# TensorE expert loop of the MoE section: two experts per trip, with the step bookkeeping for the other engines

A Trainium2 kernel in raw Bass, reviewed for correctness before it was run.

## The reference

~~~python
import math
import jax, jax.numpy as jnp
from jax import lax
import numpy as np
D_MODEL = 1024
BATCH = 1
SEQ = 256
DEPTH = 2
N_A_LAYERS = DEPTH // 2
N_B_LAYERS = DEPTH - N_A_LAYERS
N_DENSE_LAYERS = (DEPTH + 1) // 2
N_MOE_LAYERS = DEPTH // 2
N_META = 16
RG_BLOCK_WIDTH = 128
D_RNN = (4 * D_MODEL // 3) // RG_BLOCK_WIDTH * RG_BLOCK_WIDTH
N_RG_BLOCKS = D_RNN // RG_BLOCK_WIDTH
CONV_WIDTH = 4
RG_C = 8.0
N_HEADS = D_MODEL // 64
QK_NOPE = 64
QK_ROPE = 32
V_HEAD = 64
KV_LORA = D_MODEL // 4
Q_LORA = 3 * D_MODEL // 8
ROPE_THETA = 10000.0
Q_BLOCK = 128
D_FF = 3 * D_MODEL
N_EXPERTS = 8
TOP_K = 2
E_FF = 7 * D_MODEL // 2
RMS_EPS = 1e-6
kernel_name = "yoco_rglru_mla_moe_hybrid"
def rms_norm(x, gain):
    xf = x.astype(jnp.float32)
    y = xf * lax.rsqrt(jnp.mean(xf * xf, axis=-1, keepdims=True) + RMS_EPS) * gain.astype(jnp.float32)
    return y.astype(x.dtype)
def rope_tables(t_len):
    pos = jnp.arange(t_len, dtype=jnp.float32)
    inv = ROPE_THETA ** (-jnp.arange(0, QK_ROPE, 2, dtype=jnp.float32) / QK_ROPE)
    ang = pos[:, None] * inv[None, :]
    return jnp.cos(ang), jnp.sin(ang)
def apply_rope(x, cos, sin):
    xf = x.astype(jnp.float32)
    x1, x2 = jnp.split(xf, 2, axis=-1)
    out = jnp.concatenate([x1 * cos - x2 * sin, x2 * cos + x1 * sin], axis=-1)
    return out.astype(x.dtype)
def _lru_combine(e1, e2):
    a1, b1 = e1
    a2, b2 = e2
    return a1 * a2, a2 * b1 + b2
def rglru_block(u, w_in, conv_w, conv_b, ga_w, ga_b, gx_w, gx_b, lam, w_out):
    b, t, _ = u.shape
    y, xr = jnp.split(u @ w_in, 2, axis=-1)
    xp = jnp.pad(xr, ((0, 0), (CONV_WIDTH - 1, 0), (0, 0)))
    xc = conv_b + sum(xp[:, k:k + t] * conv_w[k] for k in range(CONV_WIDTH))
    xb = xc.reshape(b, t, N_RG_BLOCKS, RG_BLOCK_WIDTH)
    r = jax.nn.sigmoid(jnp.einsum('btnc,ncd->btnd', xb, ga_w).reshape(b, t, D_RNN) + ga_b)
    ig = jax.nn.sigmoid(jnp.einsum('btnc,ncd->btnd', xb, gx_w).reshape(b, t, D_RNN) + gx_b)
    log_a = -RG_C * r.astype(jnp.float32) * jax.nn.softplus(-lam.astype(jnp.float32))
    a = jnp.exp(log_a)
    bx = jnp.sqrt(-jnp.expm1(2.0 * log_a)) * (ig * xc).astype(jnp.float32)
    _, hs = lax.associative_scan(_lru_combine, (a, bx), axis=1)
    return (jax.nn.gelu(y) * hs.astype(u.dtype)) @ w_out
def shared_latent_kv(h, kv_norm, w_dkv, latent_norm, w_ukv, cos, sin):
    b, t, _ = h.shape
    u = rms_norm(h, kv_norm)
    ckv, k_rope = jnp.split(u @ w_dkv, [KV_LORA], axis=-1)
    ckv = rms_norm(ckv, latent_norm)
    kv = (ckv @ w_ukv).reshape(b, t, N_HEADS, QK_NOPE + V_HEAD)
    k_nope, v = jnp.split(kv, [QK_NOPE], axis=-1)
    k_rope = apply_rope(k_rope, cos, sin)
    return k_nope, k_rope, v
def mla_block(u, k_nope, k_rope, v, w_dq, q_norm, w_uq, w_o, cos, sin):
    b, t, _ = u.shape
    cq = rms_norm(u @ w_dq, q_norm)
    q = (cq @ w_uq).reshape(b, t, N_HEADS, QK_NOPE + QK_ROPE)
    q_nope, q_rope = jnp.split(q, [QK_NOPE], axis=-1)
    q_rope = apply_rope(q_rope, cos[:, None, :], sin[:, None, :])
    n_blk = -(-t // Q_BLOCK)
    pad = n_blk * Q_BLOCK - t
    padt = lambda z: jnp.pad(z, [(0, 0), (0, pad)] + [(0, 0)] * (z.ndim - 2))
    q_nope, q_rope, kn, kr, vv = padt(q_nope), padt(q_rope), padt(k_nope), padt(k_rope), padt(v)
    scale = (QK_NOPE + QK_ROPE) ** -0.5
    neg = jnp.finfo(jnp.float32).min
    outs = []
    for blk in range(n_blk):
        s0, e = blk * Q_BLOCK, (blk + 1) * Q_BLOCK
        s = (jnp.einsum('bqhd,bkhd->bhqk', q_nope[:, s0:e], kn[:, :e])
             + jnp.einsum('bqhr,bkr->bhqk', q_rope[:, s0:e], kr[:, :e])).astype(jnp.float32) * scale
        mask = jnp.arange(s0, e)[:, None] >= jnp.arange(e)[None, :]
        p = jax.nn.softmax(jnp.where(mask, s, neg), axis=-1).astype(vv.dtype)
        outs.append(jnp.einsum('bhqk,bkhd->bqhd', p, vv[:, :e]))
    o = jnp.concatenate(outs, axis=1)[:, :t].reshape(b, t, N_HEADS * V_HEAD)
    return o @ w_o
def swiglu(u, w_gate_up, w_down):
    g, up = jnp.split(u @ w_gate_up, 2, axis=-1)
    return (jax.nn.silu(g) * up) @ w_down
def moe_swiglu(u, router_w, router_b, w_gate_up, w_down):
    b, t, d = u.shape
    tok = u.reshape(b * t, d)
    logits = (tok @ router_w).astype(jnp.float32) + router_b.astype(jnp.float32)
    probs = jax.nn.softmax(logits, axis=-1)
    top_p, top_i = lax.top_k(probs, TOP_K)
    top_p = top_p / jnp.sum(top_p, axis=-1, keepdims=True)
    gate = jnp.sum(jax.nn.one_hot(top_i, N_EXPERTS, dtype=jnp.float32) * top_p[..., None], axis=1)
    y = jnp.zeros_like(tok)
    for ex in range(N_EXPERTS):
        y = y + gate[:, ex:ex + 1].astype(tok.dtype) * swiglu(tok, w_gate_up[ex], w_down[ex])
    return y.reshape(b, t, d)
def setup_inputs(seed: int = 0) -> dict:
    key = jax.random.key(seed)
    ks = iter(jax.random.split(key, 48))
    nrm = lambda shape, fan_in: jax.random.normal(next(ks), shape, jnp.float32) * (fan_in ** -0.5)
    gain = lambda shape: 1.0 + 0.02 * jax.random.normal(next(ks), shape, jnp.float32)
    small = lambda shape, s=0.02: s * jax.random.normal(next(ks), shape, jnp.float32)
    na, nb, nd, nm = N_A_LAYERS, N_B_LAYERS, N_DENSE_LAYERS, N_MOE_LAYERS
    a_c = jax.random.uniform(next(ks), (na, D_RNN), jnp.float32, 0.9, 0.999)
    a_base = a_c ** (1.0 / RG_C)
    lam = jnp.log(a_base) - jnp.log1p(-a_base)
    return {
        "x": jax.random.normal(next(ks), (BATCH, SEQ, D_MODEL), jnp.float32),
        "meta_tokens": jax.random.normal(next(ks), (N_META, D_MODEL), jnp.float32),
        "a_pre_norm": gain((na, D_MODEL)),
        "a_w_in": nrm((na, D_MODEL, 2 * D_RNN), D_MODEL),
        "a_conv_w": nrm((na, CONV_WIDTH, D_RNN), CONV_WIDTH),
        "a_conv_b": small((na, D_RNN)),
        "a_gate_a_w": nrm((na, N_RG_BLOCKS, RG_BLOCK_WIDTH, RG_BLOCK_WIDTH), RG_BLOCK_WIDTH),
        "a_gate_a_b": small((na, D_RNN)),
        "a_gate_x_w": nrm((na, N_RG_BLOCKS, RG_BLOCK_WIDTH, RG_BLOCK_WIDTH), RG_BLOCK_WIDTH),
        "a_gate_x_b": small((na, D_RNN)),
        "a_lambda": lam,
        "a_w_out": nrm((na, D_RNN, D_MODEL), D_RNN),
        "a_post_norm": gain((na, D_MODEL)),
        "kv_norm": gain((D_MODEL,)),
        "kv_w_dkv": nrm((D_MODEL, KV_LORA + QK_ROPE), D_MODEL),
        "kv_latent_norm": gain((KV_LORA,)),
        "kv_w_ukv": nrm((KV_LORA, N_HEADS * (QK_NOPE + V_HEAD)), KV_LORA),
        "b_pre_norm": gain((nb, D_MODEL)),
        "b_w_dq": nrm((nb, D_MODEL, Q_LORA), D_MODEL),
        "b_q_norm": gain((nb, Q_LORA)),
        "b_w_uq": nrm((nb, Q_LORA, N_HEADS * (QK_NOPE + QK_ROPE)), Q_LORA),
        "b_w_o": nrm((nb, N_HEADS * V_HEAD, D_MODEL), N_HEADS * V_HEAD),
        "b_post_norm": gain((nb, D_MODEL)),
        "f_pre_norm": gain((nd, D_MODEL)),
        "f_w_gate_up": nrm((nd, D_MODEL, 2 * D_FF), D_MODEL),
        "f_w_down": nrm((nd, D_FF, D_MODEL), D_FF),
        "f_post_norm": gain((nd, D_MODEL)),
        "m_pre_norm": gain((nm, D_MODEL)),
        "m_router_w": nrm((nm, D_MODEL, N_EXPERTS), D_MODEL),
        "m_router_b": small((nm, N_EXPERTS), 0.01),
        "m_w_gate_up": nrm((nm, N_EXPERTS, D_MODEL, 2 * E_FF), D_MODEL),
        "m_w_down": nrm((nm, N_EXPERTS, E_FF, D_MODEL), E_FF),
        "m_post_norm": gain((nm, D_MODEL)),
    }
def reference(x, meta_tokens,
              a_pre_norm, a_w_in, a_conv_w, a_conv_b, a_gate_a_w, a_gate_a_b, a_gate_x_w, a_gate_x_b,
              a_lambda, a_w_out, a_post_norm,
              kv_norm, kv_w_dkv, kv_latent_norm, kv_w_ukv,
              b_pre_norm, b_w_dq, b_q_norm, b_w_uq, b_w_o, b_post_norm,
              f_pre_norm, f_w_gate_up, f_w_down, f_post_norm,
              m_pre_norm, m_router_w, m_router_b, m_w_gate_up, m_w_down, m_post_norm):
    b = x.shape[0]
    h = jnp.concatenate([jnp.broadcast_to(meta_tokens.astype(x.dtype)[None], (b, N_META, x.shape[2])), x], axis=1)
    t = h.shape[1]
    cos, sin = rope_tables(t)
    k_nope = k_rope = v = None
    for layer in range(DEPTH):
        if layer < N_A_LAYERS:
            i = layer
            mix = rglru_block(rms_norm(h, a_pre_norm[i]), a_w_in[i], a_conv_w[i], a_conv_b[i],
                              a_gate_a_w[i], a_gate_a_b[i], a_gate_x_w[i], a_gate_x_b[i],
                              a_lambda[i], a_w_out[i])
            h = h + rms_norm(mix, a_post_norm[i])
        else:
            if layer == N_A_LAYERS:
                k_nope, k_rope, v = shared_latent_kv(h, kv_norm, kv_w_dkv, kv_latent_norm, kv_w_ukv, cos, sin)
            i = layer - N_A_LAYERS
            mix = mla_block(rms_norm(h, b_pre_norm[i]), k_nope, k_rope, v,
                            b_w_dq[i], b_q_norm[i], b_w_uq[i], b_w_o[i], cos, sin)
            h = h + rms_norm(mix, b_post_norm[i])
        j = layer // 2
        if layer % 2 == 0:
            ff = swiglu(rms_norm(h, f_pre_norm[j]), f_w_gate_up[j], f_w_down[j])
            h = h + rms_norm(ff, f_post_norm[j])
        else:
            ff = moe_swiglu(rms_norm(h, m_pre_norm[j]), m_router_w[j], m_router_b[j], m_w_gate_up[j], m_w_down[j])
            h = h + rms_norm(ff, m_post_norm[j])
    return h[:, N_META:]
_drawn_inputs = setup_inputs
def setup_inputs(seed=0):
    import zlib
    import numpy as np
    out = dict(_drawn_inputs(seed))
    spreads = {}
    factors = {'a_gate_a_b': 4.531, 'b_q_norm': 8.0, 'm_post_norm': 6.145}
    for name, (base, spread) in spreads.items():
        noise = np.random.default_rng([zlib.crc32(name.encode()), seed]).standard_normal(out[name].shape)
        drawn = base * np.exp(spread * noise) if base else spread * noise
        out[name] = __import__('jax').numpy.asarray(drawn.astype(out[name].dtype))
    for name, factor in factors.items():
        out[name] = (out[name] * factor).astype(out[name].dtype)
    return out
~~~

## The kernel before

This version passed the check below.

Parts that the change does not touch are left out, as marked.

~~~python
from contextlib import ExitStack
import numpy as np
import concourse.bass as bass
from concourse import mybir
ALU = mybir.AluOpType
ACT = mybir.ActivationFunctionType
F32 = mybir.dt.float32
F32R = mybir.dt.float32r
I32 = mybir.dt.int32
AX_X = mybir.AxisListType.X
P = 128
D = 1024
KD = D // P
META, SEQ = 16, 256
T = META + SEQ
XB = [(0, 128), (128, 128), (256, 16)]
TB = [(META, 128), (META + 128, 128)]
NB = len(TB)
KB = [(0, META)] + TB
KX = META + P + META + P
SW = 448
ALL, REAL = slice(0, T), slice(META, T)
RNN = 1280
RB = RNN // P
HB = RB // 2
CONV = 4
HEADS, NOPE, ROPE, VD = 16, 64, 32, 64
QK = NOPE + ROPE
LORA, QLORA = 256, 384
KL, KQ = LORA // P, QLORA // P
FF = 3072
KF = FF // P
NE, TOPK = 8, 2
EF = 3584
NT = 512
KE = EF // P
CAP = 96
ROUNDS = -(-SEQ // CAP)
GROUP = 32
NG = CAP // GROUP
EPS = 1e-6
CHUNK = 2048
FIRST_PIECE = 13
RAW, SPLIT = 6, 3
LAG = 3
BANKS = 6
PARAM = {}
# ... lines 48 to 53 left out
NPARAM = _n
CONST = {}
_n = 0
for _name, _w in (("ident", P), ("ones", P), ("tri", P), ("iota", P), ("valid", NB), ("expert", 3 * NE),
                  ("mask0", META + 128), ("mask1", T), ("cos", T), ("sin", T)):
    CONST[_name] = (_n, _n + _w)
    _n += _w
NCONST = _n
# ... lines 62 to 75 left out
PLAN = chunk_plan()
CH = {(name, j): n for n, (name, j, _) in enumerate(PLAN)}
NC0 = len(PLAN)
PAIRED = CH[("dqr", 0)]
def landings(n):
    return n // RAW + 1 + (n >= PAIRED and n % RAW == PAIRED % RAW)
SECTIONS = ((0, 512), (2048, 384))
PLACE = {(n, g): divmod(NG * n + g, 4) for n in range(4) for g in range(NG)}
# ... lines 84 to 89 left out
EPLAN = expert_chunks()
EC = len(EPLAN)
RING = 14 * CHUNK
WORDS = [4 * SECTIONS[u][1] if kind != "down" else CHUNK for kind, u, _ in EPLAN]
OFFSET = [sum(WORDS[:c]) % RING for c in range(EC)]
LANDINGS = EC // 2
GATE_END, UP_END = (7, 23), (15, 31)
DOWN = 4 * KD
# ... lines 98 to 103 left out
TURNED = ((), (0, 1, 2), (3, 4, 5), (6, 7))
QUERIES = [[] for _ in range(HEADS)]
# ... lines 106 to 134 left out
TILES = tile_plan()
TN = {(name, j): n for n, (name, j, _) in enumerate(TILES)}
EMPTIED = [sum(x[2] == TILES[n][2] for x in TILES[:n + 1]) for n in range(len(TILES))]
NORMS = [("a", KD), ("ao", KD), ("f", KD), ("fo", KD), ("b", KD), ("ckv", KL), ("cq", KQ), ("bo", KD)]
NORM = {name: i for i, (name, _) in enumerate(NORMS)}
PARTS = [("a", KD), ("f", KD), ("kv", KD), ("b", KD), ("ckv", KL), ("cq", KQ), ("o", KD)]
PART = {name: sum(k for _, k in PARTS[:i]) for i, (name, _) in enumerate(PARTS)}
NORMED = {name: n - PART["ckv"] for name, n in PART.items()}
WIDE = {"cq": REAL, "bo": REAL}
SLOTS = ROUNDS * NE * CAP
XZ = -(-(SLOTS + CAP) // P)
YZ = -(-(SLOTS + CAP - NE * CAP) // P)
ZEROED = 16 * (XZ + YZ)
DECAYS = [(0, 0, 3), (0, 3, 5), (1, 5, 8), (1, 8, RB)]
GELUS = [(0, 4), (4, 6), (6, 8), (8, RB)]
ADDED = {name: (i + 1) * (KD - 2) for i, name in enumerate(("ao", "f", "fo", "b", "bo"))}
RES = {"ao": 0, "fo": KD, "bo": 2 * KD}
SQ = {"f": 0, "b": KD, "m": 2 * KD}
# ... lines 153 to 177 left out
def yoco_kernel(nc, w, params, consts, gain_rows, x_tok, out):
    with ExitStack() as ctx:
        def sb(name, shape, dt=F32, stack=None):
            return (stack or ctx).enter_context(nc.sbuf_tensor(name, shape, dt))
        def sem(name):
            return ctx.enter_context(nc.semaphore(name))
# ... lines 184 to 189 left out
        banks = [ctx.enter_context(nc.psum_tensor(f"bank{i}", [P, 512], F32)) for i in range(8)]
# ... lines 191 to 210 left out
        sq = mix_sq[:, KD:2 * KD, :]
        with ExitStack() as ph:
            x_norm = sb("x_norm", [P, 3, D], stack=ph)
        with ExitStack() as ph:
            xr_gy = sb("xr_gy", [P, RB, T + CONV - 1], stack=ph)
            xc = sb("xc", [P, RB, T], stack=ph)
# ... lines 217 to 222 left out
        th = (mix_sq[:, RB:RB + HB, :], th_b[:, :, :])
        with ExitStack() as ph:
            f_silu = sb("f_silu", [P, 2, T], stack=ph)
            f_h = sb("f_h", [P, 4, T], stack=ph)
            hid_hi = sb("hid_hi", [P, KF, T], F32R, stack=ph)
            hid_lo = sb("hid_lo", [P, KF, T], F32R, stack=ph)
            blank = sb("blank", [P, D // 4], stack=ph)
        with ExitStack() as ph:
            qT_odd = sb("qT_odd", [QK, 4, SEQ], stack=ph)
        with ExitStack() as ph:
            ckv = sb("ckv", [P, KL, T], stack=ph)
            ckv_hi = sb("ckv_hi", [P, KL, KX], F32R, stack=ph)
# ... lines 235 to 237 left out
            cq_lo = sb("cq_lo", [P, KQ, T], F32R, stack=ph)
            with ExitStack() as ph2:
                ub_hi = sb("ub_hi", [P, KD, T], F32R, stack=ph2)
                ub_lo = sb("ub_lo", [P, KD, T], F32R, stack=ph2)
# ... lines 242 to 253 left out
        SC = [(0, META, META + P), (META + P + 16, 0, KX)]
# ... lines 255 to 272 left out
        x_slots = nc.dram_tensor("x_slots", (XZ * P, D), F32, kind="Internal").ap()
        y_slots = nc.dram_tensor("y_slots", (NE * CAP + YZ * P, D), F32, kind="Internal").ap()
# ... lines 275 to 324 left out
        FIRST = PLAN[0][2] // 2
# ... lines 326 to 361 left out
        CASTS = {8: (0, 0), 9: (0, 1), 11: (1, 0), 12: (1, 1), 14: (2, 0), 15: (2, 1)}
        LOWS = {10: (0, 0), 11: (0, 1), 13: (1, 0), 14: (1, 1), 16: (2, 0), 17: (2, 1)}
        step = {}
        block = ctx.enter_context(nc.Block())
        @block.tensor
        def _(pe):
            count = [0]
            def mark(ins, *keys):
                ins.then_inc(pe_done, 1)
                count[0] += 1
                for key in keys:
                    step[key] = count[0]
            def bank_of(name, j):
                n = TN[(name, j)]
# ... lines 376 to 404 left out
            def sum_added(name, at=ALL):
                pe.wait_ge(sq_added, ADDED[name])
                nc.tensor.matmul(banks[6 + NORM[name] % 2][:, at], ones, sq[:, 0, at], start=True, stop=False)
            def sum_taken(name):
                sum_added(name)
# ... lines 410 to 422 left out
            for _ in range(7):
                nc.tensor.matmul(banks[7][:, 0:256], warm[:, 0:P], warm[:, P:], start=True, stop=True)
            pe.wait_ge(in_ident, 16)
            for b in range(3):
# ... lines 427 to 434 left out
            def gates(half):
                wa, wx = chunk("ga", half), chunk("gx", half)
                for m in range(half * HB, half * HB + HB):
                    pe.wait_ge(xc_lo_done, m + 1)
                    for name, wc, key in (("r", wa, "ga"), ("i", wx, "gx")):
                        ps = bank_of(name, m)
                        last = product(ps[:, 0:T], [x[:, m % HB, :] for x in wc], (xc_hi[:, m, :], xc_lo[:, m, :]), True, True)
                        mark(last, ("tile", TN[(name, m)]),
                             *([("chunk", CH[(key, half)])] if m % HB == HB - 1 else []))
# ... lines 444 to 471 left out
            def keep_busy(n, bank=6):
                for _ in range(n):
                    nc.tensor.matmul(banks[bank][:, :], ident, con[:, 0:NT], start=True, stop=True)
            pe.wait_ge(in_const, 16)
            for m in range(KD):
# ... lines 477 to 546 left out
            def scores(h):
                ps = bank_of("s", h)
                for b in range(NB):
                    c, k0, kn = SC[b]
                    last = nc.tensor.matmul(ps[:, c:c + kn], qT[h // 4 % 2][:, h % 4, P * b:P * b + P], kT[:, h, k0:k0 + kn],
                                            start=True, stop=True)
                mark(last, ("tile", TN[("s", h)]))
            def turn_probs(h):
                pe.wait_ge(prob_done, h + 1)
                ps = bank_of("pt", h)
                p = s_sb[:, h % 4, :]
                for i, c in enumerate((0, SC[1][0] + META, SC[1][0] + META + P + META, P)):
                    last = nc.tensor.transpose(ps[:, P * i:P * i + P], p[:, c:c + P], ident)
                mark(last, ("tile", TN[("pt", h)]))
            def weigh_pair(h):
                ps = banks[6 + h // 2 % 2]
                if h >= 4:
                    pe.wait_ge(act_lo, PART["o"] + h // 2 - 1)
                pe.wait_ge(emptied["A"], EMPTIED[TN[("pt", h + 1)]])
                two = [(ps[VD * i:VD * i + VD, :], pT[:, (h + i) % 4, :], slice(VD * (h + i), VD * (h + i) + VD)) for i in range(2)]
                for o, p, c in two:
                    nc.tensor.matmul(o[:, 0:2 * P], v_tok[:, 0, c], p[:, 0:2 * P], start=True, stop=False)
                for o, p, c in two:
                    nc.tensor.matmul(o[:, P:2 * P], v_tok[:, 1, c], p[:, 2 * P:3 * P], start=False, stop=False)
                for b in range(NB):
                    for o, p, c in two:
                        last = nc.tensor.matmul(o[:, P * b:P * b + P], v_meta[:, b, c], p[:, 3 * P:4 * P], start=False,
                                                stop=(b == 1))
                mark(last, ("weighed", h), ("weighed", h + 1))
            pe.wait_ge(act_lo, PART["cq"] + KQ)
            def queries(g, parts=(0, 1, 2, 3)):
                wc = chunk("uq", g)
                for i in parts:
                    name, m = (("qn", 2 * g), ("qn", 2 * g + 1), ("qro", g), ("qsw", g))[i]
                    columns_tile(name, m, wc, P * i, (cq_hi, cq_lo), KQ, P, *([("chunk", CH[("uq", g)])] if i == 3 else []),
                                 at=REAL)
            queries(0)
            queries(1, (0, 1))
            for h in range(HEADS):
                g = h // 4
                if h % 4 == 0:
                    pe.wait_ge(emptied["A"], EMPTIED[TN[("qn", 2 * g + 1)]])
                    pe.wait_ge(qrope_done, g + 1)
                    pe.wait_ge(krope_copied, 3)
                scores(h)
                for group, part in QUERIES[h]:
                    queries(group, (part,))
                if h >= LAG:
                    turn_probs(h - LAG)
                if h >= LAG + 3 and (h - LAG) % 2 == 1:
                    weigh_pair(h - LAG - 3)
            for h in range(HEADS - LAG, HEADS):
                turn_probs(h)
                if (h - HEADS) % 2 == 1:
                    weigh_pair(h - 3)
            weigh_pair(HEADS - 2)
            for j in range(4):
                wc = chunk("b_out", j)
                for m in (2 * j, 2 * j + 1):
                    columns_tile("b_out", m, wc, P * (m % 2), u, KD, P, *([("chunk", CH[("b_out", j)])] if m % 2 else []),
                                 need=None if m else "o", at=REAL)
            sum_added("bo", REAL)
            sum_emptied("bo", "b_out", KD - 1, sq[:, KD - 1, REAL])
            pe.wait_ge(gw_done, 1)
            keep_busy(4, 4)
            zeros = cn("mask1")[:, 0:NB * NE]
            nc.tensor.matmul(banks[6][:, 0:NB * NE], ones, zeros, start=True, stop=False)
            for k in range(KD):
                pe.wait_ge(res_done, RES["bo"] + k + 1)
                for b, (t0, n) in enumerate(TB):
                    last = nc.tensor.transpose(banks[2 * b + k // 4][:, P * (k % 4):P * (k % 4) + P],
                                               hT[:, k, t0:t0 + n], ident)
                    if k % 4 == 3:
                        mark(last, ("h_tok", b, k // 4))
                for b, (t0, n) in enumerate(TB):
                    nc.tensor.matmul(banks[6][:, NE * b:NE * b + NE], hT[:, k, t0:t0 + n], gw[:, k, :],
                                     start=False, stop=False)
            last = nc.tensor.matmul(banks[6][:, 0:NB * NE], ones, zeros, start=False, stop=True)
            mark(last, "logits")
            keep_busy(2, 4)
            pe.wait_ge(assigned, 1)
            a = rt[:, 0, :]
            nc.tensor.matmul(banks[7][:, 0:NB * NE], cn("tri"), a, start=True, stop=False)
            mark(nc.tensor.matmul(banks[7][:, NE:NB * NE], ones, a[:, 0:NE], start=False, stop=True), "positions")
            nc.tensor.matmul(banks[6][:, 0:NE], ones, a[:, 0:NE], start=True, stop=False)
            mark(nc.tensor.matmul(banks[6][:, 0:NE], ones, a[:, NE:NB * NE], start=False, stop=True), "totals")
            pe.wait_ge(u_done, 2 * NB)
            pe.wait_ge(sel_done, 1)
            for k in range(KD):
                for b in range(NB):
                    last = nc.tensor.matmul(banks[4 + k // 4][:, CAP * (k % 4):CAP * (k % 4) + CAP],
                                            u_tok[:, b, P * k:P * k + P], sel[:, b, :], start=(b == 0), stop=(b == NB - 1))
                if k % 4 == 3:
                    mark(last, ("first_x", k // 4))
            pe.wait_ge(sel_end_done, 1)
            for b in range(NB):
                last = nc.tensor.transpose(banks[6][0:CAP, P * b:P * b + P], sel_end[:, b, :], ident)
            mark(last, "last_turned")
            pe.wait_ge(h_tok_done, 2 * NB)
            pe.wait_ge(rounds_ready, 1)
            rounds = pe.value_load(rounds_i[0:1, 0:1], min_val=1, max_val=ROUNDS)
            base = step["loop"] = count[0]
            def expert(it):
                def emark(ins, *keys):
                    mark(ins, *(("e",) + key for key in keys))
                def landed_chunk(c):
                    pe.wait_ge(ring_landed[c % LANDINGS], it * 32 + 16 * (c // LANDINGS + 1))
                    return ring[:, OFFSET[c]:OFFSET[c] + WORDS[c]]
                def strip(q, t, width):
                    return banks[q][GROUP * t:GROUP * t + GROUP, 0:width]
                def group(g):
                    return slice(GROUP * g, GROUP * g + GROUP)
                def turn(u, q):
                    pe.wait_ge(eh_done, it * 2 * NG + (NG * u + q + 1))
                    if u == 0 and q == 0:
                        pe.wait_ge(selT_done, 1)
                        pe.wait_ge(y_left, it + 1)
                        pe.wait_ge(y_right, it * 3 + 3)
                    if u == 0 and q == 2:
                        pe.wait_ge(eT_by_act, it * 4 + 1)
                    parts = SECTIONS[u][1] // P
                    for i in range(parts):
                        last = nc.tensor.transpose(banks[(6 + q % 2) if u == 0 else q][:, P * i:P * i + P],
                                                   e_h[:, q, bass.ds(i, P, step=parts)], ident)
                    emark(last, ("turned", u, q))
                def turn_x(half):
                    for f in range(4):
                        c = NT * half + P * f
                        last = nc.tensor.transpose(banks[3 + half][:, CAP * f:CAP * f + CAP], x_rows[0:CAP, c:c + P],
                                                   ident[0:CAP, 0:CAP])
                    emark(last, ("x", half))
                def weigh(q, t, block, g, n, w, start, stop):
                    u, tile, i = block
                    bank, at = PLACE[(tile, g)]
                    return nc.tensor.matmul(strip(q, t, NT), eT[u][:, bank, P * i + GROUP * at:P * i + GROUP * at + GROUP],
                                            w[:, n, :], start=start, stop=stop)
                for c, (kind, u, part) in enumerate(EPLAN):
                    w = landed_chunk(c)
                    if kind != "down":
                        if c == 0:
                            pe.wait_ge(x_by_act, it * 4 + 4)
                            pe.wait_ge(x_by_dve, it * 4 + 4)
                        if c == GATE_END[1] - 7:
                            pe.wait_ge(silu_done, it * 2 * NG + NG)
                        if c == UP_END[1] - 7:
                            pe.wait_ge(eh_done, it * 2 * NG + NG)
                        width = SECTIONS[u][1]
                        for n in range(4):
                            for g in range(NG):
                                q, t = PLACE[(n, g)]
                                last = nc.tensor.matmul(strip(q + 3 * (kind == "up"), t, width), x_T[:, part, group(g)],
                                                        w[:, width * n:width * n + width],
                                                        start=(part == 0), stop=(part == KD - 1))
                    else:
                        d = c - DOWN
                        if d == 0:
                            pe.wait_ge(eT_by_act, it * 4 + 2)
                            pe.wait_ge(eT_by_dve, it * 2 + 1)
                        if d == 8:
                            pe.wait_ge(eT_by_act, it * 4 + 4)
                            pe.wait_ge(eT_by_dve, it * 2 + 2)
                        rows2 = w.rearrange("p (r n c) -> p r n c", r=2, n=2)
                        start, stop = d == 0, c == EC - 1
                        for r, block in enumerate(part):
                            for t, (g, n) in enumerate(((0, 0), (1, 0), (2, 0), (0, 1))):
                                weigh(6, t, (u, *block), g, n, rows2[:, r], start and r == 0, stop and r == 1)
                        for r, block in enumerate(part):
                            for g in (1, 2):
                                last = weigh(7, 2 * r + g - 1, (u, *block), g, 1, rows2[:, r], start, stop)
                    emark(last, ("chunk", c))
                    if c == GATE_END[1] - 6:
                        turn(0, 0)
                        turn(0, 1)
                    if c == GATE_END[1] - 4:
                        turn(0, 2)
                    if c == DOWN + 1:
                        for q in range(NG):
                            turn(1, q)
                    if c == DOWN + 6:
                        pe.wait_ge(x_landed, it * 16 + 16)
                        for half in range(2):
                            turn_x(half)
            with pe.Fori(0, rounds) as r:
                with nc.Fori(0, NE, engines=(mybir.EngineType.PE,), hint_back_edge=True) as e:
                    expert(r * NE + e)
            step["per_expert"] = count[0] - base
            last_it = rounds * NE
            for n in range(2):
                if n == 0:
                    pe.wait_ge(y_left, last_it + 1)
                else:
                    pe.wait_ge(y_right, last_it * 3 + 3)
                for b in range(NB):
                    mark(nc.tensor.matmul(banks[2 * n + b][:, :], selT[0:CAP, b, :], y_exp[0:CAP, NT * n:NT * n + NT],
                                          start=True, stop=True), ("last_scattered", 2 * n + b))
        def at(eng, *key):
            eng.wait_ge(pe_done, step[key if len(key) > 1 else key[0]])
        def at_tile(eng, name, j):
            at(eng, "tile", TN[(name, j)])
            return banks[TN[(name, j)] % BANKS]
        def at_expert(eng, it, *key):
            eng.wait_ge(pe_done, it * step["per_expert"] + step[("e",) + key])
        def at_final(eng, rounds, *key):
            eng.wait_ge(pe_done, rounds * (NE * step["per_expert"]) + (step[key if len(key) > 1 else key[0]] - step["per_expert"]))
        def slot_free(eng, n):
            if n >= SPLIT:
                at(eng, "chunk", n - SPLIT)
        @block.sync
        def _(sp):
            for b, (t0, n) in enumerate(XB):
                sp.dma_start(x_in[0:n, b, :], x_tok[t0:t0 + n, :]).then_inc(in_x[b], 16)
            sp.dma_start(par[:], params).then_inc(in_par, 16)
            sp.dma_start(con[:, 0:2 * P], consts[:, 0:2 * P]).then_inc(in_ident, 16)
            for n, (name, j, cols) in enumerate(PLAN):
                if n == RAW:
                    sp.dma_start(con[:, 2 * P:], consts[:, 2 * P:]).then_inc(in_const, 16)
                if n >= RAW:
                    sp.wait_ge(lo_done, n - RAW + 1)
                src = source(name, j)
                if name == "dqr":
                    rope = raw[n % RAW][:, KD * P:cols].rearrange("p (k n) -> p k n", k=KD)
                    sp.dma_start(rope, w_dkv[:, :, LORA:LORA + ROPE]).then_inc(landed[n % RAW], 16)
                    cols = KD * P
                sp.dma_start(raw[n % RAW][:, 0:cols].rearrange("p (k n) -> p k n", k=src.shape[1]), src)\
                    .then_inc(landed[n % RAW], 16)
            def ring_free(it, c):
                d = used_before(c)
                if d >= 0:
                    at_expert(sp, it, "chunk", d)
                elif it is not FIRST_EXPERT:
                    sp.wait_ge(pe_done, it * step["per_expert"] + (step[("e", "chunk", d + EC)] - step["per_expert"]))
                elif c < RAW:
                    sp.wait_ge(lo_done, NC0 - RAW + c + 1)
                elif c < RAW + 2 * SPLIT:
                    at(sp, "chunk", NC0 - SPLIT + (c - RAW) // 2)
                else:
                    at(sp, "logits")
            def expert_loads(it, e):
                up = w["m_w_gate_up"][0, bass.ds(e, 1)].rearrange("a (k p) n -> p (a k) n", p=P)
                down = w["m_w_down"][0, bass.ds(e, 1)]
                tiles = [down[:, n0:n0 + 4 * width].rearrange("a (n p i) c -> p (a n) i c", p=P, n=4)
                         for n0, width in SECTIONS]
                for c, (kind, u, part) in enumerate(EPLAN):
                    if c == 17:
                        sp.wait_ge(y_left, it + 1)
                        sp.wait_ge(y_right, it * 3 + 3)
                        sp.dma_start(y_slots[bass.ds(it * CAP, CAP), :], y_exp[0:CAP, :]).then_inc(y_stored, 16)
                    if c == 18:
                        sp.wait_ge(x_by_act, it * 4 + 4)
                        sp.wait_ge(x_by_dve, it * 4 + 4)
                        sp.wait_ge(x_sent, 16 * 2 * NB)
                        sp.dma_start(x_rows[0:CAP, :], x_slots[bass.ds(it * CAP + CAP, CAP), :]).then_inc(x_landed, 16)
                    ring_free(it, c)
                    n0, width = SECTIONS[u]
                    if kind != "down":
                        col = n0 + (EF if kind == "up" else 0)
                        src = up[:, part, col:col + 4 * width]
                        dst = ring[:, OFFSET[c]:OFFSET[c] + WORDS[c]]
                    else:
                        (n, i), (n2, i2) = part
                        dst = ring[:, OFFSET[c]:OFFSET[c] + WORDS[c]].rearrange("p (r c) -> p r c", r=2)
                        src = tiles[u][:, n, i:i + 2, :] if n == n2 else tiles[u][:, n:n + 2, i, :]
                    sp.dma_start(dst, src).then_inc(ring_landed[c % LANDINGS], 16)
            FIRST_EXPERT = 0
            expert_loads(FIRST_EXPERT, 0)
            with sp.Fori(1, NE) as e:
                expert_loads(e, e)
            sp.wait_ge(rounds_ready, 1)
            rounds = sp.value_load(rounds_i[0:1, 0:1], min_val=1, max_val=ROUNDS)
            with sp.If(rounds > 1):
                with sp.Fori(1, rounds) as r:
                    with sp.Fori(0, NE) as e:
                        expert_loads(r * NE + e, e)
            for i in range(2 * NB):
                n, b = i // NB, i % NB
                sp.wait_ge(fin_done, i + 1)
                sp.dma_start(out[P * b:P * b + P, NT * n:NT * n + NT], h_tok[:, b, NT * n:NT * n + NT])\
                    .then_inc(out_written, 16)
            sp.wait_ge(out_written, 16 * 2 * NB)
        @block.gpsimd
        def _(pool):
            steps = [0]
            def link(ins):
                ins.then_inc(pool_link, 1)
                steps[0] += 1
                pool.wait_ge(pool_link, steps[0])
            pool.wait_ge(in_par, 16)
            pool.wait_ge(dve_step, 2)
            link(nc.gpsimd.tensor_scalar(lt[0], pr("lam"), -1.0, 0.0, ALU.mult, ALU.max))
            link(nc.gpsimd.tensor_scalar(lt[1], lt[0], 2.0, None, ALU.mult))
            nc.gpsimd.tensor_tensor(lt[1], lt[1], pr("lam"), ALU.add).then_inc(lam_abs, 1)
            pool.wait_ge(lam_ratio, 1)
            link(nc.gpsimd.tensor_tensor(lt[3], lt[2], lt[3], ALU.mult))
            link(nc.gpsimd.tensor_tensor(lt[4], lt[3], lt[3], ALU.mult))
            link(nc.gpsimd.tensor_scalar(lt[5], lt[4], 1.0 / 19, None, ALU.mult))
            for d in (17, 15, 13, 11, 9, 7, 5, 3):
                link(nc.gpsimd.tensor_scalar(lt[5], lt[5], 1.0 / d, None, ALU.add))
                link(nc.gpsimd.tensor_tensor(lt[5], lt[5], lt[4], ALU.mult))
            link(nc.gpsimd.tensor_scalar(lt[5], lt[5], 1.0, None, ALU.add))
            link(nc.gpsimd.tensor_tensor(lt[5], lt[5], lt[3], ALU.mult))
            link(nc.gpsimd.tensor_scalar(lt[0], lt[0], -4.0, None, ALU.mult))
            link(nc.gpsimd.tensor_scalar(lt[5], lt[5], -8.0, None, ALU.mult))
            gate_bias = par[:, PARAM["ga_b"][0]:PARAM["gx_b"][1]]
            link(nc.gpsimd.tensor_scalar(gate_bias, gate_bias, 0.5, None, ALU.mult))
            nc.gpsimd.tensor_tensor(c8, lt[5], lt[0], ALU.add).then_inc(c8_done, 1)
            pool.wait_ge(c8_done, 1)
            def add_squares(name, ready, at=ALL):
                for m in range(1, KD - 1):
                    pool.wait_ge(*ready(m))
                    if m > 1:
                        pool.wait_ge(sq_added, ADDED[name] - (KD - 1 - m))
                    nc.gpsimd.tensor_tensor(sq[:, 0, at], sq[:, 0, at], sq[:, m, at], ALU.add).then_inc(sq_added, 1)
            add_squares("ao", lambda m: (emptied["A"], EMPTIED[TN[("a_out", m)]]))
            add_squares("f", lambda m: (sq_ready, SQ["f"] + m + 1))
            nc.gpsimd.memset(blank[:], 0.0).then_inc(blank_done, 1)
            pool.wait_ge(blank_done, 1)
            zero_rows = blank[:, None, :].to_broadcast([P, 4, D // 4])
            for i in range(XZ):
                pool.dma_start(x_slots[P * i:P * i + P, :].rearrange("p (r n) -> p r n", r=4), zero_rows)\
                    .then_inc(zeroed, 16)
            for i in range(YZ):
                later = y_slots[NE * CAP + P * i:NE * CAP + P * i + P, :]
                pool.dma_start(later.rearrange("p (r n) -> p r n", r=4), zero_rows).then_inc(zeroed, 16)
            add_squares("fo", lambda m: (emptied["A"], EMPTIED[TN[("f_down", m)]]))
            add_squares("b", lambda m: (sq_ready, SQ["b"] + m + 1))
            pool.wait_ge(pads_zeroed, 1)
            pool.wait_ge(zeroed, ZEROED)
            stair = cn("mask0")[:, META:META + P]
            nc.gpsimd.memset(v_meta[:], 0.0)
            nc.gpsimd.memset(s_mask[:], 0.0).then_inc(pool_step, 1)
            pool.wait_ge(pool_step, 1)
            nc.gpsimd.tensor_copy(s_mask[:, 0:P], stair)
            nc.gpsimd.tensor_copy(s_mask[:, SW - P:SW], stair)
            nc.gpsimd.memset(s_mask[:, SW - P - META:SW - P], -1.0e30).then_inc(mask_done, 1)
            pool.wait_ge(mask_done, 1)
            pool.wait_ge(krope_done, 1)
            at(pool, "tile", TN[("cq", KQ - 1)])
            r = rope_a[NOPE:QK, None, :].to_broadcast([ROPE, HEADS, T])
            nc.gpsimd.tensor_copy(kT[NOPE:QK, :, 0:META + P], r[:, :, 0:META + P])
            nc.gpsimd.tensor_copy(kT[NOPE:QK, :, META + P:KX - P], r[:, :, 0:META])
            nc.gpsimd.tensor_copy(kT[NOPE:QK, :, KX - P:KX], r[:, :, META + P:T]).then_inc(krope_copied, 1)
            for half in range(2):
                pool.wait_ge(krope_copied, half + 1)
                pool.wait_ge(emptied["A"], EMPTIED[TN[("kn", 4 * half + 3)]])
                k = kT[0:NOPE, 8 * half:8 * half + 8, :]
                nc.gpsimd.tensor_copy(k[:, :, META + P:KX - P], k[:, :, 0:META]).then_inc(krope_copied, 1)
            add_squares("bo", lambda m: (emptied["A"], EMPTIED[TN[("b_out", m)]]), REAL)
            pool.wait_ge(res_done, RES["bo"] + 1)
            pool.dma_start(grow[:], gain_rows[0:1, 0:D].to_broadcast([P, D])).then_inc(in_rows, 16)
            pool.dma_start(rbias[:], gain_rows[0:1, D:D + NE].to_broadcast([P, NE])).then_inc(in_rows, 16)
            at(pool, "logits")
            nc.gpsimd.memset(y_exp[:, 0:NT], 0.0).then_inc(y_left, 1)
            nc.gpsimd.memset(y_exp[:, NT:D], 0.0).then_inc(y_right, 3)
            def picks(i):
                return bass.IndirectOffsetOnAxis(ap=i, axis=0)
            pool.wait_ge(zeroed, ZEROED)
            pool.wait_ge(u_done, 2 * NB)
            pool.wait_ge(index_done, 1)
            for k in range(2):
                for b in range(NB):
                    i = NB * k + b
# ... lines 908 to 927 left out
        def _(act):
# ... lines 929 to 1222 left out
            rounds = act.value_load(rounds_i[0:1, 0:1], min_val=1, max_val=ROUNDS)
            def expert(it):
                for u in range(2):
                    width = SECTIONS[u][1]
# ... lines 1227 to 1239 left out
                nc.scalar.copy(y_exp[0:GROUP, NT:D], banks[6][CAP:P, :]).then_inc(y_right, 1)
            with act.Fori(0, rounds) as r:
                with act.Fori(0, NE) as e:
                    expert(r * NE + e)
            prime(ACT.Sqrt)
            for i in range(2 * NB):
# ... lines 1246 to 1252 left out
        def _(dve):
# ... lines 1254 to 1511 left out
            nc.vector.tensor_tensor(gw[:], pr("router_w").rearrange("p (k e) -> p k e", k=KD),
                                    pr("m_pre")[:, :, None].to_broadcast([P, KD, NE]), ALU.mult)
            nc.vector.tensor_scalar(weight, cn("expert")[:, 0:NB * NE], -1.0, 3.0 * NE, ALU.mult, ALU.add)
            nc.vector.tensor_scalar(first, cn("expert")[:, 0:NB * NE], -float(NE), float(CAP), ALU.add, ALU.mult)\
                .then_inc(gw_done, 1)
            link(nc.vector.memset(s_sb[:, :, META + P:SC[1][0]], 0.0))
# ... lines 1518 to 1660 left out
            rounds = dve.value_load(rounds_i[0:1, 0:1], min_val=1, max_val=ROUNDS)
            def expert(it):
                for u in range(2):
                    width = SECTIONS[u][1]
# ... lines 1665 to 1678 left out
                for i in range(2):
                    c = slice(GROUP * i, GROUP * i + GROUP)
                    nc.vector.tensor_tensor(y_exp[GROUP * i + GROUP:GROUP * i + 2 * GROUP, NT:D], banks[7][c, :], y_part[c, :],
                                            ALU.add).then_inc(y_right, 1)
            with dve.Fori(0, rounds) as r:
                with dve.Fori(0, NE) as e:
                    expert(r * NE + e)
            dve.wait_ge(acc_done, 3 * NB + 1)
            for i in range(2 * NB):
# ... lines 1688 to 1709 left out
_WEIGHTS = ["a_w_in", "a_gate_a_w", "a_gate_x_w", "a_w_out", "kv_w_dkv", "kv_w_ukv", "b_w_dq", "b_w_uq", "b_w_o",
            "f_w_gate_up", "f_w_down", "m_w_gate_up", "m_w_down"]
_VECTORS = {"a_pre": "a_pre_norm", "conv_b": "a_conv_b", "ga_b": "a_gate_a_b", "gx_b": "a_gate_x_b",
# ... lines 1713 to 1715 left out
def shape_constants():
# ... lines 1717 to 1724 left out
    put("expert", np.tile(np.arange(NE) + NE, 3)[None, :])
# ... lines 1726 to 1733 left out
    put("cos", np.tile(cos, (P // half, 1)))
    put("sin", np.tile(np.concatenate([-sin, sin]), (P // ROPE, 1)))
    return c
def kernel(**inputs):
    import concourse.bacc as _bacc
    from concourse.bass_utils import run_bass_kernel_spmd as _run
    x = {k: np.ascontiguousarray(v) for k, v in inputs.items()}
    params = np.zeros((P, NPARAM), np.float32)
# ... lines 1742 to 1754 left out
    aps = {n: nc.dram_tensor(f"in_{n}", a.shape, F32, kind="ExternalInput").ap() for n, a in arrays.items()}
    out = nc.dram_tensor("out_0", (SEQ, D), F32, kind="ExternalOutput").ap()
# ... lines 1757 to 1760 left out
~~~

## The change

The change unrolls TensorE's expert loop by two, so that one trip of the inner loop runs an even and an odd expert and the loop takes half as many back edges. `per_expert` is measured after the first copy. The step table is saved at that point and restored after the second copy, so the other engines keep computing their `pe_done` targets as expert number times `per_expert` plus the first copy's offset.

~~~diff
--- before.py
+++ after.py
@@ -726,11 +726,14 @@
                         pe.wait_ge(x_landed, it * 16 + 16)
                         for half in range(2):
                             turn_x(half)
             with pe.Fori(0, rounds) as r:
-                with nc.Fori(0, NE, engines=(mybir.EngineType.PE,), hint_back_edge=True) as e:
-                    expert(r * NE + e)
-            step["per_expert"] = count[0] - base
+                with pe.Fori(0, NE // 2) as pair:
+                    expert(r * NE + pair * 2)
+                    step["per_expert"] = count[0] - base
+                    marked = dict(step)
+                    expert(r * NE + pair * 2 + 1)
+                    step.update(marked)
             last_it = rounds * NE
             for n in range(2):
                 if n == 0:
                     pe.wait_ge(y_left, last_it + 1)
~~~

## The check

The check is the build for the chip, then a run in the instruction-level simulator with its race detector on. The run must end, and the outputs must be finite and agree with the reference within bounds. The ways it can end:

A. it passes
B. a data race: two accesses to the same memory (SBUF, PSUM or DRAM) that nothing orders, a PSUM bank conflict among them
C. a semaphore race: a wait that different increments can meet, or an increment or clear that is not ordered with a wait and can change what the wait sees
D. deadlock or hang: instructions wait on each other for ever, whether the build finds the cycle, the simulator stops, or the run times out
E. NaN or inf turns up in an output or on the way
F. wrong values: finite, but they differ from the reference by more than the check allows
G. a read of memory that was never written or still holds another tile's data, or an access out of bounds
H. the build refuses the kernel: no space, an operand or instruction that the hardware rules do not allow, or a check of the builder such as low-precision accumulation
I. the chip stops the program with an error

## The review, before the run

**Trips and expert numbers.** `NE // 2` is 4, and the copies run `r * NE + pair * 2` and `r * NE + pair * 2 + 1`. Together they visit experts 0 to 7 of each round once, in the old order. Nothing else in the body depends on the loop variable.

**Waits inside the body.** All scale with `it`: `ring_landed[c % LANDINGS], it * 32 + ...`, `eh_done, it * 2 * NG + ...`, `y_right, it * 3 + 3`, `x_landed, it * 16 + 16`. The odd copy gets `it` one higher, so each matches its producer's per-expert increment. The bank and buffer order is unchanged. No new race appears in `x_T`, `eT`, `ring` or banks 0 to 7.

**Marks per expert.** `emark` fires once per chunk. There are 32 gate and up chunks (`DOWN = 4 * KD`) and 14 down chunks (28 row blocks, two per chunk), so 46. This agrees with `LANDINGS = EC // 2` and 32 semaphore counts per expert. `turn` adds 3 for each `u`, so 6, and `turn_x` adds 2. `per_expert` is therefore 54. It is taken after the first copy, as `count[0] - base`, and is correct.

**Step table for in-loop waits.** The second copy overwrites every `("e", ...)` key with a value 54 higher. `step.update(marked)` puts the first copy's values back. `at_expert` then computes `it * 54 + base + k`, which is right for even and odd experts. The `ring_free` form with `- step["per_expert"]` is right too.

**Step table after the loop.** This is the place of least trust. `step` is restored, but `count[0]` is not. The traced counter leaves the loops at base + 108, where it used to leave at base + 54. The following marks, `("last_scattered", 2 * n + b)`, take their steps from that counter: base + 109 to base + 112.

The consumer formula is unchanged: `rounds * (NE * step["per_expert"]) + (step[...] - step["per_expert"])`. It removes one traced body from the step and adds all executed bodies. Two bodies are now traced, so one body of 54 remains too many.

Let R be `rounds`.

- The loops add R × 8 × 54 = 432R increments, whichever way they are unrolled.
- The final value of `pe_done` is base + 432R + 4, because four `last_scattered` marks follow.
- The wait for `last_scattered` 0 asks for 432R + (base + 109 − 54) = base + 432R + 55.

The target is 51 above the highest value the semaphore can reach. TensorE has no further instructions after those four matmuls, so nothing can supply the difference. This holds for every R.

**Who is caught.** The final consumers' lines are not shown. Banks 0 to 3 receive the last scatter, and something must wait for it before reading them. `at_final` is the only visible helper that turns a post-loop mark into a runtime target, and a plain `at` would give a value passed long before the end of the loop. The epilogue on VectorE or ScalarE therefore stops there. `fin_done` then does not advance, and SyncE stays at `sp.wait_ge(fin_done, i + 1)`, so the output is never completed. This is the unsatisfiable semaphore wait that the Trainium skill's "Debugging Trainium Hangs" page names first among kernel-level causes.

**Could another failure come first?** The expert loop itself runs correctly, so values and memory contents are as before up to the epilogue. The error makes the wait too late, not too early, so it gives no data race or stale read. No tile, shape or dtype changes. `pe.Fori` nested in `pe.Fori`, with `r * NE + e` expressions, has a counterpart on ScalarE, VectorE and SyncE. Dropping `hint_back_edge` affects only time. A build refusal over registers or code size for the doubled body is possible but has no support in the code.

**Chances.** A 2%, B 1%, C 1%, D 93%, E 0%, F 1%, G 0%, H 2%, I 0%.

Forecast: D.

## The result

The version deadlocked.

~~~text
DeadlockException: Deadlock detected!
simulate(): machine quiescent with 15 timeline(s) still parked — deadlock:
  core 0 I-6367: parked on SemWait { wait: SyncWait { sync_type: semaphore, id: 221, ant_name: Some("fin_done"), wait_mode: sem_ge_imm, wait_value: Some(1), wait_reg: None }, receive_overhead_ns: 0 }
  core 0 I-7631: parked on DeviceAcquire { device: Engine { engine: Activation, component: WAIT_STAGE }, role: OTHER, parts: DeviceParts { mask: 65535, mode: 0 } }
  core 0 I-7631: parked on SemWait { wait: SyncWait { sync_type: semaphore, id: 218, ant_name: Some("added"), wait_mode: sem_ge_imm, wait_value: Some(1), wait_reg: None }, receive_overhead_ns: 8 }
  core 0 I-7633: parked on DeviceAcquire { device: Engine { engine: Activation, component: WAIT_STAGE }, role: OTHER, parts: DeviceParts { mask: 65535, mode: 0 } }
  core 0 I-7635: parked on DeviceAcquire { device: Engine { engine: Activation, component: WAIT_STAGE }, role: OTHER, parts: DeviceParts { mask: 65535, mode: 0 } }
  core 0 I-7637: parked on DeviceAcquire { device: Engine { engine: Activation, component: WAIT_STAGE }, role: OTHER, parts: DeviceParts { mask: 65535, mode: 0 } }
  core 0 I-7639: parked on DeviceAcquire { device: Engine { engine: Activation, component: WAIT_STAGE }, role: OTHER, parts: DeviceParts { mask: 65535, mode: 0 } }
  core 0 I-8836: parked on SemWait { wait: SyncWait { sync_type: semaphore, id: 143, ant_name: Some("pe_done"), wait_mode: sem_ge_reg, wait_value: None, wait_reg: Some("DVE_tmp_8833") }, receive_overhead_ns: 7 }
  core 0 I-8838: parked on DeviceAcquire { device: Engine { engine: DVE, component: WAIT_STAGE }, role: OTHER, parts: DeviceParts { mask: 65535, mode: 0 } }
  core 0 I-8869: parked on DeviceAcquire { device: Engine { engine: Activation, component: WAIT_STAGE }, role: OTHER, parts: DeviceParts { mask: 65535, mode: 0 } }
  core 0 I-8874: parked on SemWait { wait: SyncWait { sync_type: semaphore, id: 97, ant_name: Some("barrier_Pool_Activation_PE_DVE_SP_release"), wait_mode: sem_ge_imm, wait_value: Some(1), wait_reg: None }, receive_overhead_ns: 12 }
  core 0 I-8880: parked on SemWait { wait: SyncWait { sync_type: semaphore, id: 96, ant_name: Some("barrier_Pool_Activation_PE_DVE_SP_gather"), wait_mode: sem_ge_imm, wait_value: Some(4), wait_reg: None }, receive_overhead_ns: 8 }
  The program has branches, so an instruction said to be still to come may never run.
[cut]
~~~

## The repair

A later version passed the same check. Against the failing version:

~~~diff
--- before.py
+++ after.py
@@ -727,18 +727,19 @@
                         for half in range(2):
                             turn_x(half)
             with pe.Fori(0, rounds) as r:
                 with pe.Fori(0, NE // 2) as pair:
                     expert(r * NE + pair * 2)
                     step["per_expert"] = count[0] - base
                     marked = dict(step)
                     expert(r * NE + pair * 2 + 1)
                     step.update(marked)
+                    count[0] -= step["per_expert"]
             last_it = rounds * NE
             for n in range(2):
                 if n == 0:
                     pe.wait_ge(y_left, last_it + 1)
                 else:
                     pe.wait_ge(y_right, last_it * 3 + 3)
                 for b in range(NB):
                     mark(nc.tensor.matmul(banks[2 * n + b][:, :], selT[0:CAP, b, :], y_exp[0:CAP, NT * n:NT * n + NT],
                                           start=True, stop=True), ("last_scattered", 2 * n + b))
~~~

## Why

**The fault.** Three things have to agree: what `mark` counts while the code is traced, what `pe_done` holds at run time, and what the other engines compute from `step`. `mark` does `count[0] += 1` each time it is traced, so a loop body counts once per traced copy. After the change the body is traced twice, through `expert(r * NE + pair * 2)` and `expert(r * NE + pair * 2 + 1)`.

The change measures `step["per_expert"]` after the first copy and restores the table with `step.update(marked)`. It does not restore `count[0]`. The marks that follow the loops, `("last_scattered", 2 * n + b)`, take their numbers from that counter.

**The arithmetic.** One expert makes 46 chunk marks, 6 from `turn` and 2 from `turn_x`, so 54. The 46 comes from `DOWN = 4 * KD` and 14 paired down chunks; the body of `expert_chunks` is among the lines left out.

With `base` the count before the loops and R the rounds:

- The counter leaves the loops at base + 108, so the first `last_scattered` step is base + 109.
- `at_final` computes `rounds * (NE * step["per_expert"]) + (step[...] - step["per_expert"])`, which is 432R + base + 55.
- At run time the loops add 432R and the four final matmuls add 4, so `pe_done` ends at base + 432R + 4.

The target is 51 above the last value, for every R.

**The order of events.** In TensorE's code come the loops, the waits on `y_left` and `y_right`, four marked matmuls, and the end of its block. In VectorE's code come its expert loop, `dve.wait_ge(acc_done, 3 * NB + 1)`, and the final loop, whose body is left out.

The tool shows I-8836 parked on `pe_done` with `wait_mode: sem_ge_reg` and register `DVE_tmp_8833`, so the target was read from a register. `fin_done` >= 1 is SyncE's first wait in its output loop. An Activation instruction is parked on `added` >= 1. By elimination, the two barrier waits most likely belong to the remaining engines, TensorE and GpSimd; the tool counts 15 parked timelines, of which 12 are printed.

So TensorE, which owes the increments, had most likely already finished. VectorE waits for a count that no instruction remains to supply, and SyncE's wait is most likely downstream of it.

**The repair.** The one added line, `count[0] -= step["per_expert"]`, takes the second traced copy back out of the counter. The first `last_scattered` step becomes base + 55 and its wait becomes base + 432R + 1. That is exactly the value of `pe_done` when that matmul completes.

This is a cure: the target is the right one, not merely a lower one that lets the wait pass. The later version passed the same check, race detector included. That line is the only difference between the two versions. The twofold body, the new loop nest and the dropped `hint_back_edge` remain in the passing version, so none of them deadlocks by itself; the twofold body does so only with the counter left uncorrected.

**Not settled.** The value in `DVE_tmp_8833` is not printed. The lines that wait through `at_final`, and those that increment `added` and `fin_done`, are left out. That I-8836 is the wait for the first `last_scattered` mark, and that the wait on `added` hangs on VectorE, are inferences from the arithmetic, the code order and the repair.

## On a chip

The fault would hang a chip too: the wait asks for a `pe_done` value that the whole program never produces, which the code's own arithmetic shows. The Trainium skill's "Debugging Trainium Hangs" page lists unsatisfiable semaphore waits as a cause of kernel hangs; no chip run is shown.

## The review in hindsight

The forecast and the cause were right. The deciding step was the sentence "`step` is restored, but `count[0]` is not", followed by carrying the counter through to the post-loop marks and comparing 432R + base + 55 with the highest value that `pe_done` reaches. Checking the in-loop waits first, and finding them right for odd and even experts, correctly placed the stop in the epilogue and found no earlier race.

The review left open whether VectorE or ScalarE would stop, because those lines are left out. The tool shows VectorE on `pe_done` and ScalarE on `added`. The review also predicted SyncE's stop on `fin_done`. One small slip: "All scale with `it`" overlooks `pe.wait_ge(selT_done, 1)`, a fixed threshold that the unrolling does not affect.

## What to carry to other kernels

When a loop body is unrolled in a kernel that numbers semaphore steps while it is traced, list every piece of trace-time state the body moves: the step table, the running counter and the per-trip size. Restoring one and leaving another can keep every wait inside the loop right while the first wait after the loop is wrong. Compare each post-loop target with the value the semaphore holds when the awaited instruction completes, counted from executed trips and not from traced copies: a higher target may never be reached, and a lower one lets the wait pass too early.
